# A change to a kernel

A Trainium2 kernel in raw Bass. Each change is traced through the code before it is run; then its result is given, and at the end why.

## The inputs

From the reference program:

~~~python
D_MODEL = 1024
BATCH = 1
SEQ = 512
DEPTH = 1
D_MIX = D_MODEL
D_RET = D_MIX // 2
D_POOL = D_MIX - D_RET
RET_HEADS = 8
RET_HEAD_DIM = D_RET // RET_HEADS
RET_CHUNK = 128
ROPE_BASE = 10000.0
POOL_WINDOWS = (2, 4, 8, 16)
POOL_GROUPS = len(POOL_WINDOWS)
POOL_GROUP_DIM = D_POOL // POOL_GROUPS
D_IN_PROJ = 4 * D_RET + D_POOL
N_EXPERTS = 32
TOP_K = 4
D_EXPERT = D_MODEL
SWIGLU_LIMIT = 7.0
SWIGLU_ALPHA = 1.702
PLE_DIM = 256
NORM_EPS = 1e-5
GN_EPS = 1e-5
CHUNK = 64
ROPE_THETA = 10000.0
RMS_EPS = 1e-6
NEG_INF = -1e30
A_HEADS = 8
A_HEAD_DIM = 64
A_WIDTH = A_HEADS * A_HEAD_DIM
IDX_HEADS = 8
IDX_DIM = 64
IDX_ROPE_DIM = 32
TOPK_MAX = 256
SPARSE_Q_BLOCK = 32
B_HEADS = 8
B_NOPE_DIM = 64
B_ROPE_DIM = 32
B_QK_DIM = B_NOPE_DIM + B_ROPE_DIM
B_V_DIM = 64
B_WIDTH = B_HEADS * B_V_DIM
Q_LORA = 384
KV_LORA = 256
DENSE_Q_BLOCK = 128
D_MIX_2 = A_WIDTH + B_WIDTH
_drawn_inputs = setup_inputs
def setup_inputs(seed=0):
    out = dict(first_inputs(seed))
    for name, value in second_inputs(seed + 1).items():
        if name != "x":
            out[name + "_2"] = value
    return out
def setup_inputs(seed=0):
    import zlib
    import numpy as np
    out = dict(_drawn_inputs(seed))
    spreads = {}
    factors = {'expert_b_gate_up': 5.548,
     'expert_b_down': 6.203,
     'norm_ple_w': 8.0,
     'norm_gain_2': 6.672,
     'a_q_norm_2': 8.0,
     'a_k_norm_2': 8.0,
     'b_q_latent_norm_2': 8.0,
     'b_kv_latent_norm_2': 8.0,
     'b_q_norm_2': 8.0,
     'b_k_norm_2': 8.0}
    for name, (base, spread) in spreads.items():
        noise = np.random.default_rng([zlib.crc32(name.encode()), seed]).standard_normal(out[name].shape)
        drawn = base * np.exp(spread * noise) if base else spread * noise
        out[name] = __import__('jax').numpy.asarray(drawn.astype(out[name].dtype))
    for name, factor in factors.items():
        out[name] = (out[name] * factor).astype(out[name].dtype)
    return out
~~~

## The kernel

This version passes the check below. Parts that the changes do not touch are left out, as marked.

~~~python
from contextlib import ExitStack
import numpy as np
import concourse.bass as bass
from concourse import mybir
F32 = mybir.dt.float32
F32R = mybir.dt.float32r
BF16 = mybir.dt.bfloat16
I32 = mybir.dt.int32
U32 = mybir.dt.uint32
ALU = mybir.AluOpType
ACT = mybir.ActivationFunctionType
X = mybir.AxisListType.X
ds = bass.ds
P = 128
S, D = 512, 1024
NT = S // P
KD = D // P
HEADS, DH = 8, 64
D_RET = HEADS * DH
WINDOWS = (2, 4, 8, 16)
PAD = max(WINDOWS)
E, TOPK = 32, 4
LIMIT, ALPHA = 7.0, 1.702
PLE = 256
NITEM = 48
EPS1, EPS2 = 1e-5, 1e-6
NEG = -1e30
TAKEN = -3e38
KEEP = 128
Q_LORA, KV_LORA = 384, 256
DQ_B = 96
HALF_A, HALF_I = DH // 2, 16
C_QA, C_KA, C_VA, C_GA, C_QI = 0, 512, 1024, 1536, 2048
C_KI, C_WI, C_CQ, C_CKV, C_KR, C_GB = 2560, 2624, 2632, 3016, 3272, 3304
# ... lines 35 to 37 left out
INDEX_TURN = (2, 2)
INDEX_SCORES = ((2, 3), (3, 0), (3, 0), (3, 1), (3, 2), (3, 3))
T_IX, T_QA, T_KA, T_LAT, T_B = 0, 5, 9, 13, 18
TWO_PI = 2 * np.pi
PI_A = 6.28125
PI_B = float(np.float32(np.floor((TWO_PI - PI_A) * 2 ** 21) / 2 ** 21))
PI_C = float(np.float32(TWO_PI - PI_A - PI_B))
ROUND = 12582912.0
class Cols:
    def __init__(self, **widths):
        self.at, self.n = {}, 0
        for name, w in widths.items():
            self.at[name] = (self.n, self.n + w)
            self.n += w
CONST = Cols(ident=P, causal=S, ustrict=P, ones=P, chunkbias=S, cos_a=NT * HALF_A, sin_a=NT * HALF_A,
             cos_i=NT * HALF_I, sin_i=NT * HALF_I, gq=NT * HEADS, gk=NT * HEADS, invw=4 * PAD,
             invfreq=HALF_A, iota32=E, iota48=NITEM, pmod=1, tok=NT)
SMALL = Cols(g_mix=KD, gn_w=4, pool_scale=4, g_ple=KD, gain2=KD, bq_lat=3, bkv_lat=2, router_b=E,
# ... lines 56 to 83 left out
def build_program(nc, d):
    ctx = ExitStack()
    with ctx:
        def sb(name, shape, dt=F32):
            return ctx.enter_context(nc.sbuf_tensor("sb_" + name, shape, dt))
        def sem(name):
            return ctx.enter_context(nc.semaphore(name))
        def dram(name, shape, dt=F32):
            return nc.dram_tensor("scratch_" + name, shape, dt, kind="Internal").ap()
# ... lines 93 to 95 left out
        wbuf = sb("wbuf", [P, 2, KD * 512])
# ... lines 97 to 101 left out
        xrows = sb("xrows", [P, NT * D])
# ... lines 103 to 110 left out
        bank = [ctx.enter_context(nc.psum_tensor(f"bank{i}", [P, 512], F32)) for i in range(8)]
        C = {k: cst[:, a:b] for k, (a, b) in CONST.at.items()}
        M = {k: sml[:, a:b] for k, (a, b) in SMALL.at.items()}
# ... lines 114 to 117 left out
        def stat(n, dt=F32):
            a = taken[0]
            taken[0] += n
            assert taken[0] <= 512
            v = st[:, a:a + n]
            return v if dt == F32 else v.bitcast(dt)
# ... lines 124 to 155 left out
        sin1 = scr[:, 128:256].rearrange("p (t f) -> p t f", t=NT)
        ang = scr[:, 256:384]
        turns = scr[:, 384:512]
        ctmp = scr[:, 512:640]
        yzero = scr[:, 1024:1024 + D]
        onehot = scr[:, 0:512].rearrange("p (a e) -> p a e", e=E)
        prod = scr[:, 512:1024].rearrange("p (a e) -> p a e", e=E)
        cmp48 = scr[:, 1024:1024 + NITEM * E].rearrange("p (i e) -> p i e", e=E)
        route = scr[:, 2560:3072]
        logits = route[:, 0:128].rearrange("p (t e) -> p t e", e=E)
        member = route[:, 128:256].rearrange("p (t e) -> p t e", e=E)
        gdense = route[:, 256:384].rearrange("p (t e) -> p t e", e=E)
        nblk, incl, base = route[:, 384:416], route[:, 416:448], route[:, 448:480]
        more = route[:, 480:512]
        gT = xrows[0:E, 0:S]
        bdown = wbuf[0:E, 0, 3072:4096]
        braw = wbuf[0:E, 0, 0:2048]
        bparts = grow[0:96, :].bitcast(BF16)
        bpart2 = wbuf[0:E, 1, 0:1024].bitcast(BF16)
        bpart3 = wbuf[0:E, 1, 1024:2048].bitcast(BF16)
        gu_w = [ring[:, c * 2048:(c + 1) * 2048] for c in range(8)]
        dn_w = [ring[:, 16384 + c * 2048:16384 + (c + 1) * 2048].rearrange("p (j n) -> p j n", j=2) for c in range(4)]
        xg, gate_s, up_s, sig_s = (xrows[:, i * 1024:(i + 1) * 1024] for i in range(4))
        y_s = scr[:, 2048:3072]
        def part(name, n, at, words):
            return nc.alloc_sbuf_tensor_at("sb_" + name, [P, n], F32R, offset=at + 4 * words)
        x_hi = part("x_hi", KD * S, xcols_at, 0)[:, :].rearrange("p (k s) -> p k s", k=KD)
        x_lo = part("x_lo", NT * D, xrows_at, 0)[:, :].rearrange("p (t n) -> p t n", t=NT)
        dense_hi = [[part(f"dense_hi{b}{i}", 1024, ring_at, at + i * 1024) for i in range(2)]
                    for b, at in enumerate((12288, NT * D_IN2))]
        dense_lo = [[part(f"dense_lo{b}{i}", 1024, ring_at, at + 2048 + i * 1024) for i in range(2)]
                    for b, at in enumerate((12288, NT * D_IN2))]
        w_hi = [part("w_hi0", 2048, wbuf_at, 0), part("w_hi1", 2048, wbuf_at, 2048), part("w_hi2", 2048, xcols_at, 2048)]
        w_lo = [part("w_lo0", 2048, wbuf_at, 4096), part("w_lo1", 2048, wbuf_at, 6144), part("w_lo2", 2048, h_at, 0)]
        xgT_hi, xgT_lo = part("xgT_hi", 1024, xcols_at, 0), part("xgT_lo", 1024, xcols_at, 1024)
        actT_hi, actT_lo = part("actT_hi", 1024, scr_at, 0), part("actT_lo", 1024, scr_at, 1024)
# ... lines 192 to 210 left out
        krow = xcols[:, 5 * S + 768:5 * S + 1536]
        kbT = xrows[:, :].rearrange("p (a s) -> p a s", a=HEADS)
        sS = [scr[:, i * 512:(i + 1) * 512] for i in range(3)]
        index_acc = [scr[:, 0:512], scr[:, 512:1024], ring[:, o2 + 8704:o2 + 9216]]
# ... lines 215 to 218 left out
        def out_gate(g):
            c = (C_GA, C_GB)[g // 4]
            return pr2[:, g % 4, c:c + 512]
        def qbT(hd):
            return pr2[:, hd, C_KA:C_KA + S] if hd < 4 else qiT[:, hd - 4, :]
# ... lines 224 to 226 left out
        h_dram = dram("h", [S, D])
# ... lines 228 to 244 left out
        h_half_st = sem("h_half_st")
# ... lines 246 to 266 left out
        rows_st = sem("rows_st")
# ... lines 268 to 273 left out
        gT_done = sem("gT_done")
        gT_ev = sem("gT_ev")
        bd_ld = sem("bd_ld")
        bd_done = sem("bd_done")
        bd_ev = sem("bd_ev")
        braw_ld = sem("braw_ld")
        bsplit = sem("bsplit")
        bp_ld = sem("bp_ld")
# ... lines 282 to 287 left out
        w_hi_rdy = sem("w_hi_rdy")
        w_lo_rdy = sem("w_lo_rdy")
        w_used = sem("w_used")
# ... lines 291 to 345 left out
        norm_T = sem("norm_T")
# ... lines 347 to 350 left out
        gu_ld = [sem(f"gu_ld{i}") for i in range(8)]
        dn_ld = [sem(f"dn_ld{i}") for i in range(4)]
        plain_cols = [sem(f"plain_cols{i}") for i in range(2)]
        x_ld = [sem(f"x_ld{i}") for i in range(NT)]
        SQ = {"mix": 0, "moe": 1, "ple": 2, "fin": 3, "two": 4}
        NORM = {"mix": 0, "moe": 1, "ple": 2, "two": 3}
        B_MIX, B_POOL, B_RET, B_PLE, B_TWO, B_OUT = 0, 8, 12, 16, 24, 32
        block = ctx.enter_context(nc.Block())
        def in_cols(ap, n, w=512):
            return ap[:, n * 512:n * 512 + w].rearrange("(k p) n -> p k n", p=P)
        IN_ORDER = (0, 1, 4, 2, 3)
        chunks = [(in_cols(d["w_in"], n), 8, 512) for n in IN_ORDER]
        chunks += [(in_cols(d["w_out"], n), 8, 512) for n in range(2)]
        L_PLE = len(chunks)
# ... lines 365 to 369 left out
        L_UQ = len(chunks)
# ... lines 371 to 374 left out
        def dense_no(L):
            return L if L < L_UQ else L - 2
        def step_used(m):
            return 7 * (m // 4) + (m % 4 + 1 if m % 4 < 3 else 7)
        def result_done(q, t):
            return 7 * q + 4 + t
        def step_chunk(m):
            q = m // 4
            L = q if q < L_UQ else q + 2
            return L, int(L >= L_IN2), chunks[L][2]
        def chunk_used(L):
            if L in (L_UQ, L_UQ + 1):
                return (qb_done if L == L_UQ else kv_done), NT
            return dense_lo_rdy, 4 * (dense_no(L) + 1)
        def wview(L):
            _, k, w = chunks[L]
            return wbuf[:, L % 2, 0:k * w].rearrange("p (k n) -> p k n", k=k)
        @block.sync
        def _(sp):
            def load_chunk(L):
                if L >= 2:
                    used, n = chunk_used(L - 2)
                    sp.wait_ge(used, n)
                sp.dma_start(wview(L), chunks[L][0]).then_inc(w_ld[L % 2], 16)
            sp.wait_ge(x_ld[NT - 1], 16)
            for L in range(L_PLE):
                load_chunk(L)
            sp.wait_ge(dense_lo_rdy, 4 * L_PLE)
            sp.dma_start(braw, d["expert_b_gate_up"]).then_inc(braw_ld, 16)
            sp.dma_start(bdown, d["expert_b_down"]).then_inc(bd_ld, 16)
            def load_gu(e, c):
                sp.dma_start(gu_w[c], d["expert_w_gate_up"][ds(e, 1), c * P:(c + 1) * P, :].rearrange("o p n -> p (o n)")
                             ).then_inc(gu_ld[c], 16)
            def load_dn(e, c):
                sp.dma_start(dn_w[c], d["expert_w_down"][ds(e, 1), c * 256:(c + 1) * 256, :]
                             .rearrange("o (j p) n -> p (o j) n", p=P)).then_inc(dn_ld[c], 16)
            sp.wait_ge(wo_ev, 8)
            for c in range(8):
                load_gu(0, c)
            for c in range(4):
                load_dn(0, c)
            sp.wait_ge(item_rdy, 1)
            last = sp.value_load(last_item[0:1, 0:1], min_val=E - 1, max_val=NITEM - 2)
            e1 = sp.value_load(item_ei[0:1, 1:2], min_val=0, max_val=E - 1)
            for c in range(8):
                sp.wait_ge(w_lo_rdy, c + 1)
                load_gu(e1, c)
            with sp.Fori(1, last) as i:
                e_next = sp.value_load(item_ei[0:1, ds(i + 1, 1)], min_val=0, max_val=E - 1)
                for c in range(8):
                    sp.wait_ge(w_lo_rdy, 12 * i + (c - 3))
                    load_gu(e_next, c)
                e = sp.value_load(item_ei[0:1, ds(i, 1)], min_val=0, max_val=E - 1)
                for c in range(4):
                    sp.wait_ge(w_lo_rdy, 12 * i + (c + 5))
                    load_dn(e, c)
            e_last = sp.value_load(item_ei[0:1, ds(last, 1)], min_val=0, max_val=E - 1)
            for c in range(4):
                sp.wait_ge(w_lo_rdy, 12 * last + (c + 5))
                load_dn(e_last, c)
            sp.wait_ge(w_lo_rdy, 12 * last + 10)
            sp.dma_start(p_rows, d["p"].rearrange("(t p) n -> p t n", p=P)).then_inc(p_ld, 16)
            sp.dma_start(plew, d["ple_proj_w"].rearrange("(k p) n -> p k n", p=P)).then_inc(plew_ld, 16)
            sp.wait_ge(w_used, 12 * last + 12)
            sp.dma_start(h[:, 0:2, :], h_dram[0:2 * P, :].rearrange("(t p) n -> p t n", p=P)).then_inc(h_half_ld, 16)
            sp.wait_ge(yg_ld[NT - 1], 16 * TOPK)
            load_chunk(L_PLE)
            load_chunk(L_PLE + 1)
            for L in range(L_IN2, L_OUT2):
                load_chunk(L)
            sp.wait_ge(h_st, 16)
            sp.wait_ge(silu_rdy, 8)
            sp.dma_start(h[:, :, :], h_dram.rearrange("(t p) n -> p t n", p=P)).then_inc(h_ld, 16)
            for L in range(L_OUT2, len(chunks)):
                load_chunk(L)
        @block.tensor
        def _(pe):
            def to_cols(first, src, b0):
                for k in range(KD):
                    b = bank[b0 + k % 4]
                    if k >= 4:
                        pe.wait_ge(lo_ev, first + k - 3)
                    for t in range(NT):
                        mm = pe.transpose(b[:, t * P:(t + 1) * P], src(k, t), ident)
                    mm.then_inc(cols_done, 1)
            def norm_to_cols(n, first):
                pe.wait_ge(norm_rows, NT * (NORM[n] + 1))
                to_cols(first, lambda k, t: xr[:, t, k * P:(k + 1) * P], 4)
                pe.wait_ge(lo_ev, first + KD)
            def chunk_ready(L):
                pe.wait_ge(w_ld[L % 2], 16 * (L // 2 + 1))
            def dense_rows(L, lhs, t, b, cols=None):
                wv = wview(L)
                k_n, w = wv.shape[1], wv.shape[2]
                a, z = cols or (0, w)
                for k in range(k_n):
                    mm = pe.matmul(b[:, 0:z - a], lhs[:, k, t * P:(t + 1) * P], wv[:, k, a:z],
                                   start=(k == 0), stop=(k == k_n - 1))
                return mm
# ... lines 474 to 516 left out
            def scores(hd):
                a, lo = hd // 2, 64 * (hd % 2)
                for j in range(NT):
                    n = 4 * hd + j
                    if n >= 4:
                        pe.wait_ge(sc_ev, n - 3)
                    pe.matmul(bank[j][:, 0:S - j * P], qkT[lo:lo + 64, 1, a, j * P:(j + 1) * P],
                              qkT[lo:lo + 64, 0, a, j * P:S], start=True, stop=True).then_inc(sc_done, 1)
            def values(hd):
                pe.wait_ge(sc_ev, 4 * hd + 4)
                for i in range(NT):
                    for j in range(i + 1):
                        mm = pe.matmul(bank[4 + i][:, hd * DH:(hd + 1) * DH], scT[:, hd % 2, j, i * P:(i + 1) * P],
                                       proj[:, j, 2 * D_RET + hd * DH:2 * D_RET + (hd + 1) * DH],
                                       start=(j == 0), stop=(j == i))
                return mm
# ... lines 533 to 554 left out
            for k in range(KD):
# ... lines 556 to 558 left out
                for t in range(NT):
                    mm = pe.transpose(b[:, t * P:(t + 1) * P], xr[:, t, k * P:(k + 1) * P], ident)
                mm.then_inc(norm_T, 1)
            pe.wait_ge(plain_cols[0], 4)
            pe.wait_ge(plain_cols[1], 4)
# ... lines 564 to 579 left out
            for t in range(NT):
                mm = pe.transpose(bank[3][0:E, t * P:(t + 1) * P], gdense[:, t, :], ident)
            mm.then_inc(gT_done, 1)
            pe.wait_ge(gT_ev, 1)
            pe.wait_ge(bd_ld, 16)
            for n in range(2):
                for t in range(NT):
                    if n:
                        pe.wait_ge(bd_ev, t + 1)
                    pe.matmul(bank[4 + t][:, :], gT[:, t * P:(t + 1) * P], bdown[:, n * 512:(n + 1) * 512],
                              start=True, stop=True).then_inc(bd_done, 1)
            def item_T(i):
                pe.wait_ge(xg_ld, 16 * i + 16)
                for k in range(KD):
                    mm = pe.transpose(bank[6 + k // 4][:, k % 4 * P:(k % 4 + 1) * P], xg[:, k * P:(k + 1) * P], ident)
                mm.then_inc(xgT_done, 1)
            def act_T(i):
                pe.wait_ge(act_rdy, i + 1)
                for k in range(KD):
                    mm = pe.transpose(bank[6 + k // 4][:, k % 4 * P:(k % 4 + 1) * P], up_s[:, k * P:(k + 1) * P], ident)
                mm.then_inc(actT_done, 1)
            def three_passes(outs, hi, lo, w_h, w_l, first, last):
                for a, w, start, stop in ((hi, w_h, first, False), (hi, w_l, False, False), (lo, w_h, False, last)):
                    for n, b in enumerate(outs):
                        mm = pe.matmul(b[:, :], a, w[:, n * 512:(n + 1) * 512], start=start, stop=stop)
                return mm
            def gate_up(i, m, turn, mid=None):
                pe.wait_ge(xgT_ev, i + 1)
                for c in range(KD):
                    pe.wait_ge(w_lo_rdy, m + (c + 1))
                    three_passes(bank[0:4], xgT_hi[:, c * P:(c + 1) * P], xgT_lo[:, c * P:(c + 1) * P],
                                 w_hi[(c + turn) % 3], w_lo[(c + turn) % 3], c == 0, False).then_inc(w_used, 1)
                    if c == 3 and mid:
                        mid()
                pe.wait_ge(sel_rdy, i + 1)
                for n in range(4):
                    mm = pe.matmul(bank[n][:, :], sel_e[:, :], bparts[:, n * 512:(n + 1) * 512], start=False, stop=True)
                mm.then_inc(gu_done, 1)
            def down(i, m, turn):
                pe.wait_ge(actT_ev, i + 1)
                pe.wait_ge(y_free, i + 1)
                for c in range(4):
                    pe.wait_ge(w_lo_rdy, m + (c + 1))
                    for j in range(2):
                        k = 2 * c + j
                        mm = three_passes(bank[4:6], actT_hi[:, k * P:(k + 1) * P], actT_lo[:, k * P:(k + 1) * P],
                                          w_hi[(c + turn) % 3][:, j * D:(j + 1) * D], w_lo[(c + turn) % 3][:, j * D:(j + 1) * D],
                                          k == 0, k == KD - 1)
                    mm.then_inc(w_used, 1)
            pe.wait_ge(bd_ev, 8)
            pe.wait_ge(place_rdy, 1)
            last = pe.value_load(last_item[0:1, 0:1], min_val=E - 1, max_val=NITEM - 2)
            item_T(0)
            pe.wait_ge(bp_ld, 32)
            pe.wait_ge(bsplit, 3)
            gate_up(0, 0, 0)
# ... lines 636 to 669 left out
            norm_to_cols("two", B_TWO)
            def turn(n, blk):
                b = bank[4 + n % 2]
                if n >= 2:
                    pe.wait_ge(turn_ev, n - 1)
                for t in range(NT):
                    mm = pe.transpose(b[:, t * P:(t + 1) * P], blk[:, t, :], ident)
                mm.then_inc(turn_done, 1)
            def index_scores(q):
                for u in range(4 * q, 4 * q + 4):
                    t, hd = 1 + u // HEADS, u % HEADS
                    lo = 64 * (hd % 2)
                    if u >= 2:
                        pe.wait_ge(ix_relu, u - 1)
                    pe.matmul(bank[6 + u % 2][:, 0:P * (t + 1)], qiT[lo:lo + 64, hd // 2, t * P:(t + 1) * P],
                              kiT[lo:lo + 64, 0:P * (t + 1)], start=True, stop=True).then_inc(ix_done, 1)
            def turn_qk(w):
                pe.wait_ge(qa_rdy, w + 1)
                for b in range(4):
                    turn((T_QA, T_KA)[w] + b, pr2[:, :, w * 512 + b * P:w * 512 + (b + 1) * P])
# ... lines 690 to 711 left out
            def turn_heads(t, w):
                pe.wait_ge(qb_rdy, 2 * t + w + 1)
                pe.wait_ge(k_ev, t + 1)
                for half in range(2):
                    n = T_B + 4 * t + 2 * w + half
                    pe.wait_ge(turn_ev, n - 1)
                    for a in range(4):
                        hd = 4 * half + a
                        mm = pe.transpose(bank[6 + half][0:DQ_B, a * P:(a + 1) * P],
                                          (qrow, krow)[w][:, hd * DQ_B:(hd + 1) * DQ_B], ident)
                    mm.then_inc(turn_done, 1)
# ... lines 723 to 736 left out
            def unit(u):
                att, t, hd = u // 32, u // 8 % 4, u % 8
                return att, t, hd, P * (t + 1)
# ... lines 740 to 752 left out
            def at_T(u):
                att, t, hd, w = unit(u)
                pe.wait_ge(at_exp, u + 1)
                if u >= 2:
                    pe.wait_ge(pT2_ev, u - 1)
                for j in range(t + 1):
                    mm = pe.transpose(bank[2 + u % 2][:, j * P:(j + 1) * P], sS[u % 3][:, j * P:(j + 1) * P], ident)
                mm.then_inc(pT2_done, 1)
            def at_values(u):
                att, t, hd, w = unit(u)
                pe.wait_ge(pT2_ev, u + 1)
                g = u // 8
                if hd == 0 and g:
                    pe.wait_ge(o_ev, g)
                for j in range(t + 1):
                    v = pr2[:, j, (C_VA, C_QI)[att] + hd * DH:(C_VA, C_QI)[att] + (hd + 1) * DH]
                    mm = pe.matmul(bank[4][:, hd * DH:(hd + 1) * DH], sPT[u % 2][:, j, :], v,
                                   start=(j == 0), stop=(j == t))
                mm.then_inc(pv_done, 1)
# ... lines 772 to 781 left out
            to_cols(B_OUT, lambda k, t: pr2[:, t, (C_QA + k * P if k < 4 else C_CQ + (k - 4) * P):][:, 0:P], 0)
            pe.wait_ge(lo_ev, B_OUT + KD)
            for n in range(2):
                for step in range(4):
                    dense_step(L_OUT2 + n, step, bank[4 * (1 - n):4 * (1 - n) + 4])
        @block.scalar
        def _(act):
            def copy(out, in_, scale=1.0):
                return nc.scalar.activation(out, in_, ACT.Copy, scale=scale)
            def squares(n, rdy):
                for t in range(NT):
                    act.wait_ge(*rdy(t))
                    ins = nc.scalar.activation(xr[:, t, :], h[:, t, :], ACT.Square, accum_out=sumsq[:, t:t + 1])
                    ins.then_inc(norm_sq, 1)
            def high_part(n, k, b, gain=1.0):
                act.wait_ge(cols_done, n + 1)
                copy(x_hi[:, k, :], b[:, :], gain).then_inc(hi_ev, 1)
            def high_parts(first, b0, gain=None):
                for k in range(KD):
                    high_part(first + k, k, bank[b0 + k % 4], gain[:, k:k + 1] if gain is not None else 1.0)
            def cast_dense(m):
                L, b, w = step_chunk(m)
                if m % 4 == 0:
                    act.wait_ge(w_ld[L % 2], 16 * (L // 2 + 1))
                if m >= 2:
                    act.wait_ge(dense_done, step_used(m - 2))
                copy(dense_hi[b][m % 2][:, 0:2 * w].rearrange("p (k n) -> p k n", k=2),
                     wview(L)[:, 2 * (m % 4):2 * (m % 4) + 2, :]).then_inc(dense_hi_rdy, 1)
# ... lines 810 to 824 left out
            for j, n in enumerate(IN_ORDER):
                for step in range(4):
                    if j < 4 and step == 3:
                        for t in range(NT):
                            act.wait_ge(dense_done, result_done(j, t))
                            dst = uT[:, t, PAD:] if n == 4 else proj[:, t, n * 512:(n + 1) * 512]
                            copy(dst, bank[4 * (j % 2) + t][:, :]).then_inc(proj_ev, 1)
                    if (j, step) == (1, 0):
                        act.wait_ge(trig_in, 1)
# ... lines 834 to 840 left out
            for n in range(8):
                act.wait_ge(qkT_done, n + 1)
                copy(qkT[:, n // 4, n % 4, :], bank[4 * (1 - n // 4) + n % 4][:, :]).then_inc(qkT_ev, 1)
            for g in range(4):
                high_part(B_POOL + g, 4 + g, bank[g], M["pool_scale"][:, g:g + 1])
# ... lines 846 to 853 left out
                cast_dense(m)
            squares("moe", lambda t: (wo_ev, NT + t + 1))
            act.wait_ge(norm_rows, 2 * NT)
            act.dma_start(xn_dram.rearrange("(t p) n -> p t n", p=P), xr).then_inc(rows_st, 16)
            for k in range(0, KD, 2):
                act.wait_ge(norm_T, k + 1)
                copy(xc[:, k, :], bank[4 + k % 4][:, :]).then_inc(plain_cols[0], 1)
            act.wait_ge(bsplit, 3)
            act.dma_start(bparts[32:64, :], bpart2).then_inc(bp_ld, 16)
            act.dma_start(bparts[64:96, :], bpart3).then_inc(bp_ld, 16)
            act.wait_ge(gexp_in, 1)
            for t in range(NT):
                ins = nc.scalar.activation(gates[:, t * 4:(t + 1) * 4], top8[:, t * 8:t * 8 + 4], ACT.Exp,
                                           bias=negv0[:, t:t + 1], accum_out=gsum[:, t:t + 1])
            act.drain().then_inc(gexp, 1)
            act.wait_ge(gT_done, 1)
            act.wait_ge(rows_st, 16)
            copy(gT, bank[3][0:E, :]).then_inc(gT_ev, 1)
            act.wait_ge(bd_ev, 8)
            act.dma_start(h_dram[0:2 * P, :].rearrange("(t p) n -> p t n", p=P), h[:, 0:2, :]).then_inc(h_half_st, 16)
            def chunk_src(c):
                return gu_w[c] if c < 8 else dn_w[c - 8].rearrange("p j n -> p (j n)")
            def cast_w(i, c, m, turn):
                act.wait_ge((gu_ld + dn_ld)[c], 16 * i + 16)
                if not isinstance(m, int) or m >= 3:
                    act.wait_ge(w_used, m - 2)
                copy(w_hi[(c + turn) % 3][:, :], chunk_src(c)).then_inc(w_hi_rdy, 1)
            def cols_hi(i, done, ev, dst):
                act.wait_ge(done, i + 1)
                copy(dst[:, 0:512], bank[6][:, :])
                copy(dst[:, 512:1024], bank[7][:, :])
                act.drain().then_inc(ev, 1)
            def sigmoid(i):
                act.wait_ge(g_rdy, i + 1)
                nc.scalar.activation(sig_s, gate_s, ACT.Sigmoid, scale=ALPHA).then_inc(sig_rdy, 1)
            def store_y(i, used):
                act.wait_ge(w_used, used)
                copy(y_s[:, 0:512], bank[4][:, :])
                copy(y_s[:, 512:1024], bank[5][:, :])
                act.drain().then_inc(y_free, 1)
                act.dma_start(y_dram[ds(i * P, P), :], y_s).then_inc(y_st, 16)
            def item(i):
                m = 12 * i - 4
                for c in range(3):
                    cast_w(i, c, m + c, 2)
                if not isinstance(i, int):
                    store_y(i - 2, 12 * i - 4)
                for c in range(3, 7):
                    cast_w(i, c, m + c, 2)
                cols_hi(i - 1, actT_done, actT_hi_ev, actT_hi)
                cast_w(i, 7, m + 7, 2)
                for c in (8, 9, 10):
                    cast_w(i - 1, c, m + c, 2)
                cols_hi(i + 1, xgT_done, xgT_hi_ev, xgT_hi)
                sigmoid(i)
                cast_w(i - 1, 11, m + 11, 2)
                if not isinstance(i, int):
                    act.wait_ge(y_st, 16 * i - 16)
            act.nop().then_inc(y_free, 1)
            act.wait_ge(item_rdy, 1)
            last = act.value_load(last_item[0:1, 0:1], min_val=E - 1, max_val=NITEM - 2)
            for c in range(3):
                cast_w(0, c, c, 0)
            cols_hi(0, xgT_done, xgT_hi_ev, xgT_hi)
            for c in range(3, 8):
                cast_w(0, c, c, 0)
            cols_hi(1, xgT_done, xgT_hi_ev, xgT_hi)
            sigmoid(0)
            item(1)
            with act.Fori(2, last + 1) as i:
                item(i)
            for c in (8, 9):
                cast_w(last, c, 12 * last + c, 0)
            store_y(last - 1, 12 * last + 8)
            cols_hi(last, actT_done, actT_hi_ev, actT_hi)
            for c in (10, 11):
                cast_w(last, c, 12 * last + c, 0)
            act.wait_ge(y_st, 16 * last)
            store_y(last, 12 * last + 12)
# ... lines 933 to 935 left out
            for k in range(2):
                act.wait_ge(pT_done, k + 1)
                copy(p_cols[:, k, :], bank[k][:, :]).then_inc(pT_ev, 1)
            for g in range(8):
                act.wait_ge(pp_done, g + 1)
                copy(pproj[:, g, :], bank[g % 4][:, :]).then_inc(pp_ev, 1)
            squares("ple", lambda t: (combined, t + 1))
            cast_dense(28)
# ... lines 944 to 961 left out
            act.wait_ge(norm_rows, NT * (NORM["two"] + 1))
            act.dma_start(h_dram.rearrange("(t p) n -> p t n", p=P), h[:, :, :]).then_inc(h_st, 16)
            high_parts(B_TWO, 4, M["gain2"])
            def turned(n, dst, gain=1.0):
                act.wait_ge(turn_done, n + 1)
                copy(dst, bank[4 + n % 2][:, :], gain).then_inc(turn_ev, 1)
            def index_relu(q):
                for u in range(4 * q, 4 * q + 4):
                    t = 1 + u // HEADS
                    act.wait_ge(ix_done, u + 1)
                    if u >= 2:
                        act.wait_ge(ix_acc, u - 1)
                    nc.scalar.activation(ix_rel[u % 2][:, 0:P * (t + 1)], bank[6 + u % 2][:, 0:P * (t + 1)], ACT.Relu
                                         ).then_inc(ix_relu, 1)
            def projected(j):
                n = IN2_ORDER[j]
                w = min(512, D_IN2 - n * 512)
                for t in range(NT):
                    act.wait_ge(dense_done, result_done(dense_no(L_IN2 + j), t))
                    copy(pr2[:, t, n * 512:n * 512 + w], bank[t][:, 0:w]).then_inc(pr2_ev, 1)
            def squares_qk(w):
                act.wait_ge(pr2_ev, 4 * (IN2_ORDER.index(w) + 1))
                nc.scalar.activation(hspill[:, 0:2048].rearrange("p (t n) -> p t n", t=NT), pr2[:, :, w * 512:(w + 1) * 512],
                                     ACT.Square).then_inc(qk_sq, 1)
# ... lines 986 to 1021 left out
            def turned_heads(t, w):
                for half in range(2):
                    n = T_B + 4 * t + 2 * w + half
                    act.wait_ge(turn_done, n + 1)
                    if w:
                        dst = kbT[:, 4 * half:4 * half + 4, t * P:(t + 1) * P]
                    elif half:
                        dst = qiT[:, :, t * P:(t + 1) * P]
                    else:
                        dst = pr2[:, :, C_KA + t * P:C_KA + (t + 1) * P]
                    copy(dst[0:DQ_B], bank[6 + half][0:DQ_B, :].rearrange("p (a n) -> p a n", a=4)).then_inc(turn_ev, 1)
            def squares_b(n, row):
                if n:
                    act.wait_ge(bsq_used, n)
                nc.scalar.activation(bsq, row.rearrange("p (a n) -> p a n", a=HEADS), ACT.Square).then_inc(bsq_rdy, 1)
            def latent_step(u):
# ... lines 1038 to 1040 left out
                if step == 0 and t < NT:
                    act.wait_ge(qb_done, t + 1)
                    copy(qrow[:, 0:512], bank[6][:, :])
                    copy(qrow[:, 512:768], bank[7][:, 0:256]).then_inc(qb_ev, 1)
                    act.wait_ge(qb_ev, t + 1)
                    squares_b(2 * t, qrow)
# ... lines 1047 to 1061 left out
            def unit(u):
                t = u // 8 % 4
                return t, P * (t + 1)
            def exponentials(u):
                t, w = unit(u)
                act.wait_ge(at_s, u + 1)
                nc.scalar.activation(sS[u % 3][:, 0:w], sS[u % 3][:, 0:w], ACT.Exp, bias=nmax[:, u % 4:u % 4 + 1],
                                     scale=-1.0, accum_out=rs_all[:, u % 16:u % 16 + 1]).then_inc(at_exp, 1)
            def at_copy(u):
                t, w = unit(u)
                act.wait_ge(pT2_done, u + 1)
                if u >= 2:
                    act.wait_ge(pv_done, u - 1)
                copy(sPT[u % 2][:, 0:t + 1, :], bank[2 + u % 2][:, 0:w].rearrange("p (j n) -> p j n", j=t + 1)
                     ).then_inc(pT2_ev, 1)
# ... lines 1077 to 1095 left out
        def _(dve):
            v = nc.vector
            D_ = dve.drain
            asked = [0]
            def ask_rsqrt():
                asked[0] += 1
                dve.drain().then_inc(sums_rdy, 1)
            def get_rsqrt():
                dve.wait_ge(rstd_rdy, asked[0])
            def rsqrt_mean():
                ask_rsqrt()
                get_rsqrt()
            def by_tile(n, apply):
                base = NT * SQ[n]
                dve.wait_ge(norm_sq, base + 1)
                ask_rsqrt()
                for t in range(NT):
                    rdy = asked[0]
                    if t + 1 < NT:
                        dve.wait_ge(norm_sq, base + t + 2)
                        ask_rsqrt()
                    dve.wait_ge(rstd_rdy, rdy)
                    apply(t)
            def norm_to_rows(n, gain=None):
                def apply(t):
                    if gain is None:
                        ins = v.tensor_scalar(xr[:, t, :], h[:, t, :], rstd[:, t:t + 1], None, ALU.mult)
                    else:
                        ins = v.scalar_tensor_tensor(out=xr[:, t, :], in0=h[:, t, :], scalar=rstd[:, t:t + 1],
                                                     in1=gain, op0=ALU.mult, op1=ALU.mult)
                    ins.then_inc(norm_rows, 1)
                by_tile(n, apply)
            def rest(n, k, b, gain=None):
                dve.wait_ge(hi_ev, n + 1)
                src = b[:, :].rearrange("p (t n) -> p t n", t=NT)
                out = x_lo[:, :, k * P:(k + 1) * P]
                hi = x_hi[:, k, :].bitcast(F32).rearrange("p (t n) -> p t n", t=NT)
                if gain is None:
                    ins = v.tensor_tensor(out, src, hi, ALU.subtract)
                else:
                    ins = v.scalar_tensor_tensor(out=out, in0=src, scalar=gain, in1=hi, op0=ALU.mult, op1=ALU.subtract)
                ins.then_inc(lo_ev, 1)
            def rests(first, b0, gain=None):
                for k in range(KD):
                    rest(first + k, k, bank[b0 + k % 4], gain[:, k:k + 1] if gain is not None else None)
            def rest_dense(m):
                L, b, w = step_chunk(m)
                if m % 4 == 0:
                    dve.wait_ge(w_ld[L % 2], 16 * (L // 2 + 1))
                dve.wait_ge(dense_hi_rdy, m + 1)
                if m >= 2:
                    dve.wait_ge(dense_done, step_used(m - 2))
                hi, lo = (a[b][m % 2][:, 0:2 * w].rearrange("p (k n) -> p k n", k=2) for a in (dense_hi, dense_lo))
                v.tensor_tensor(lo, wview(L)[:, 2 * (m % 4):2 * (m % 4) + 2, :], hi.bitcast(F32), ALU.subtract
                                ).then_inc(dense_lo_rdy, 1)
            def rope(x1, x2, cos, sin, t):
                v.tensor_tensor(t[0], x1, cos, ALU.mult)
                v.tensor_tensor(t[1], x2, sin, ALU.mult)
                v.tensor_tensor(t[2], x2, cos, ALU.mult)
                v.tensor_tensor(t[3], x1, sin, ALU.mult)
                D_()
                v.tensor_tensor(x1, t[0], t[1], ALU.subtract)
                return v.tensor_tensor(x2, t[2], t[3], ALU.add)
            def over(ap, axis, n):
                u = ap.unsqueeze(axis)
                shape = list(u.shape)
                shape[axis] = n
                return u.to_broadcast(shape)
# ... lines 1164 to 1235 left out
            for t in range(NT):
                v.tensor_tensor(yc[t], y[t], over(mu[:, t * 8:(t + 1) * 8], 2, DH), ALU.subtract).then_inc(gn_mid, 1)
            for t in range(NT):
                dve.wait_ge(gn_sq, t + 1)
# ... lines 1240 to 1261 left out
            for k in range(1, KD, 2):
                dve.wait_ge(norm_T, k + 1)
                v.tensor_copy(xc[:, k, :], bank[4 + k % 4][:, :]).then_inc(plain_cols[1], 1)
            dve.wait_ge(braw_ld, 16)
# ... lines 1266 to 1308 left out
            D_()
            v.tensor_scalar(last_item, incl[:, E - 1:E], 1.0, None, ALU.subtract)
            v.tensor_tensor(base, incl, nblk, ALU.subtract)
            v.tensor_tensor(cmp48, over(incl, 1, NITEM), over(C["iota48"], 2, E), ALU.is_le)
            D_()
# ... lines 1314 to 1326 left out
            v.tensor_copy(tok_i, C["tok"])
            D_()
            v.tensor_copy(slot_u, slotf)
            D_()
            v.tensor_scalar(place_u, slot_u, 7, None, ALU.logical_shift_right)
            v.tensor_scalar(idx8[:, 0:16], slot_u, P - 1, None, ALU.bitwise_and)
            D_()
            v.tensor_copy(placef, place_u)
            v.tensor_copy(slotf, idx8[:, 0:16])
            D_()
            v.scalar_tensor_tensor(out=placef, in0=slotf, scalar=float(NITEM), in1=placef, op0=ALU.mult, op1=ALU.add)
            D_()
            v.tensor_copy(place_u, placef)
            dve.drain().then_inc(place_rdy, 1)
            dve.drain().then_inc(item_rdy, 1)
            for g in range(8):
                n, t = g // 4, g % 4
                dve.wait_ge(bd_done, g + 1)
                hv = h[:, t, n * 512:(n + 1) * 512]
                v.tensor_tensor(hv, hv, bank[4 + t][:, :], ALU.add).then_inc(bd_ev, 1)
            def pick(i):
                v.tensor_scalar(sel_e[:, :], item_e[0:96, ds(i, 1)].to_broadcast([96, P]), C["pmod"][0:96, :], None,
                                ALU.is_equal).then_inc(sel_rdy, 1)
            def rest_w(i, c, m, turn):
                dve.wait_ge((gu_ld + dn_ld)[c], 16 * i + 16)
                dve.wait_ge(w_hi_rdy, m + 1)
                if not isinstance(m, int) or m >= 3:
                    dve.wait_ge(w_used, m - 2)
                src = gu_w[c] if c < 8 else dn_w[c - 8].rearrange("p j n -> p (j n)")
                v.tensor_tensor(w_lo[(c + turn) % 3][:, :], src, w_hi[(c + turn) % 3][:, :].bitcast(F32), ALU.subtract).then_inc(w_lo_rdy, 1)
            def cols_lo(i, hi_ev, ev, hi, lo):
                dve.wait_ge(hi_ev, i + 1)
                for n in range(2):
                    cut = slice(n * 512, (n + 1) * 512)
                    v.tensor_tensor(lo[:, cut], bank[6 + n][:, :], hi[:, cut].bitcast(F32), ALU.subtract)
                dve.drain().then_inc(ev, 1)
            def clamp(i):
                dve.wait_ge(gu_done, i + 1)
                for n in range(4):
                    pair = bank[n][:, :].rearrange("p (n two) -> p n two", two=2)
                    v.tensor_scalar(gate_s[:, n * 256:(n + 1) * 256].unsqueeze(2), pair[:, :, 0:1], LIMIT, None, ALU.min)
                dve.drain().then_inc(g_rdy, 1)
                for n in range(4):
                    pair = bank[n][:, :].rearrange("p (n two) -> p n two", two=2)
                    v.tensor_scalar(up_s[:, n * 256:(n + 1) * 256].unsqueeze(2), pair[:, :, 1:2], LIMIT, -LIMIT, ALU.min, ALU.max)
                dve.drain().then_inc(gu_ev, 1)
            def up_times_gate():
                v.scalar_tensor_tensor(out=up_s, in0=up_s, scalar=1.0, in1=gate_s, op0=ALU.add, op1=ALU.mult)
            def times_sigmoid(i):
                dve.wait_ge(sig_rdy, i + 1)
                v.tensor_tensor(up_s, up_s, sig_s, ALU.mult).then_inc(act_rdy, 1)
            pick(0)
            last = dve.value_load(last_item[0:1, 0:1], min_val=E - 1, max_val=NITEM - 2)
            dve.wait_ge(h_half_st, 16)
            dve.wait_ge(bp_ld, 32)
            for c in range(3):
                rest_w(0, c, c, 0)
            cols_lo(0, xgT_hi_ev, xgT_ev, xgT_hi, xgT_lo)
            for c in range(3, 8):
                rest_w(0, c, c, 0)
            clamp(0)
            cols_lo(1, xgT_hi_ev, xgT_ev, xgT_hi, xgT_lo)
            pick(1)
            with dve.Fori(1, last + 1) as i:
                m = 12 * i - 4
                rest_w(i, 0, m, 2)
                up_times_gate()
                rest_w(i, 1, m + 1, 2)
                D_()
                times_sigmoid(i - 1)
                for c in range(2, 6):
                    rest_w(i, c, m + c, 2)
                cols_lo(i - 1, actT_hi_ev, actT_ev, actT_hi, actT_lo)
                for c in (6, 7):
                    rest_w(i, c, m + c, 2)
                for c in (8, 9, 10):
                    rest_w(i - 1, c, m + c, 2)
                clamp(i)
                cols_lo(i + 1, xgT_hi_ev, xgT_ev, xgT_hi, xgT_lo)
                pick(i + 1)
                rest_w(i - 1, 11, m + 11, 2)
            up_times_gate()
            D_()
            times_sigmoid(last)
            for c in (8, 9):
                rest_w(last, c, 12 * last + c, 0)
            cols_lo(last, actT_hi_ev, actT_ev, actT_hi, actT_lo)
            for c in (10, 11):
                rest_w(last, c, 12 * last + c, 0)
            def combine(t):
                dve.wait_ge(yg_ld[t], 16 * TOPK)
                for a in range(4 * t, 4 * t + 4):
                    ins = v.scalar_tensor_tensor(out=h[:, t, :], in0=ygat[:, a, :], scalar=gates[:, a:a + 1], in1=h[:, t, :],
                                                 op0=ALU.mult, op1=ALU.add)
                    if a % 4 < 3:
                        D_()
                ins.then_inc(combined, 1)
            def ask_norm(t):
                dve.wait_ge(norm_sq, NT * SQ["ple"] + t + 1)
                ask_rsqrt()
            def ple_rows(t):
                get_rsqrt()
                v.tensor_scalar(xr[:, t, :], h[:, t, :], rstd[:, t:t + 1], None, ALU.mult).then_inc(norm_rows, 1)
# ... lines 1430 to 1442 left out
            def gated(g):
                n, t = g // 4, g % 4
                hv = h[:, t, n * 512:(n + 1) * 512]
                dve.wait_ge(plg_sig, g + 1)
                v.tensor_tensor(pproj[:, g, :], pproj[:, g, :], gate_sig[t], ALU.mult)
                D_()
                v.tensor_tensor(hv, hv, pproj[:, g, :], ALU.add).then_inc(ple_ev, 1)
# ... lines 1450 to 1458 left out
            def final(t):
                v.scalar_tensor_tensor(out=h[:, t, :], in0=h[:, t, :], scalar=rstd[:, t:t + 1], in1=grow[:, :],
                                       op0=ALU.mult, op1=ALU.mult).then_inc(final_rdy, 1)
# ... lines 1462 to 1472 left out
            def index_heads():
                rope(xk[:, :, 0:16], xk[:, :, 16:32], ci, si, k4)
                rope(xi[:, :, :, 0:16], xi[:, :, :, 16:32], over(ci, 2, HEADS), over(si, 2, HEADS), i4)
                v.tensor_scalar(wi_s.rearrange("p (t a) -> p t a", t=NT), pr2[:, :, C_WI:C_WI + 8], float((64 * 8) ** -0.5), None, ALU.mult)
                v.tensor_copy(ki2[:, :, 0:64], xk)
                v.tensor_copy(ki2[:, :, 64:128], xk)
                dve.drain().then_inc(ix_rdy, 1)
                v.tensor_copy(selbias[:, 0, 0:P], C["chunkbias"][:, S - P:S])
# ... lines 1481 to 1536 left out
            def latent_norms():
                for j, (c, n) in enumerate(((C_CQ, Q_LORA), (C_CKV, KV_LORA))):
                    x = pr2[:, :, c:c + n]
                    v.tensor_tensor(x, x, over(lat_sum[:, j * NT:(j + 1) * NT], 2, n), ALU.mult).then_inc(lat_rdy, 1)
# ... lines 1541 to 1574 left out
            def head_rows(w):
                return (qrow, krow)[w].rearrange("p (a n) -> p a n", a=HEADS)
            def sum_squares(t, w):
                dve.wait_ge(bsq_rdy, 2 * t + w + 1)
                v.tensor_reduce(mu[:, 8 * w:8 * w + 8], bsq, X, ALU.add).then_inc(bsq_used, 1)
                ask_rsqrt()
            def turn_row(t, w):
                r = head_rows(w)
                rope(r[:, :, 64:80], r[:, :, 80:96], over(ci[:, t, :], 1, HEADS), over(si[:, t, :], 1, HEADS), brot
                     ).then_inc(qb_rdy, 1)
                D_()
# ... lines 1586 to 1603 left out
            def at_mask(u):
                att, t = u // 32, u // 8 % 4
                w = P * (t + 1)
                dve.wait_ge(at_done, u + 1)
                if u >= 3:
                    dve.wait_ge(pT2_done, u - 2)
                bias = selbias[:, t, 0:w] if att == 0 else C["chunkbias"][:, S - w:S]
                v.tensor_tensor_reduce(sS[u % 3][:, 0:w], bank[(0, 1, 5)[u % 3]][:, 0:w], bias, -float((DH, DQ_B)[att]) ** -0.5, 3e38,
                                       ALU.add, ALU.min, nmax[:, u % 4:u % 4 + 1])
                dve.drain().then_inc(at_s, 1)
# ... lines 1614 to 1648 left out
        def _(pool):
            g_ = nc.gpsimd
            D_ = pool.drain
            done, means = [0], [0]
            def rsqrt_mean(out, sums, n, eps):
                done[0] += 1
                pool.wait_ge(sums_rdy, done[0])
                g_.tensor_scalar(out, sums, 1.0 / n, eps, ALU.mult, ALU.add).then_inc(mean_rdy, 1)
                means[0] += 1
                pool.wait_ge(mean_rdy, means[0])
                g_.tensor_tensor(out, out, minus_half[:, 0:out.shape[1]], ALU.pow).then_inc(rstd_rdy, 1)
# ... lines 1660 to 1668 left out
            def rsqrt_tiles(eps):
                for t in range(NT):
                    rsqrt_mean(rstd[:, t:t + 1], sumsq[:, t:t + 1], D, eps)
# ... lines 1672 to 1677 left out
            for g, w in enumerate(WINDOWS):
# ... lines 1679 to 1687 left out
                D_()
                g_.tensor_tensor(uT[:, g, PAD:], mean[:, PAD:], uT[:, g, PAD:], ALU.subtract).then_inc(pooled, 1)
                D_()
            for t in range(NT):
# ... lines 1692 to 1700 left out
            pool.wait_ge(idx_ld, 16)
            pool.wait_ge(rows_st, 16)
            pool.wait_ge(gT_ev, 1)
            pool.wait_ge(bd_done, 8)
            def gather(i):
                g_.tensor_copy(idx_cur, idx_all[:, ds(i, 1)])
                D_()
                pool.indirect_dma_start(out=xg, out_offset=None, in_=xn_dram[:, :],
                                        in_offset=bass.IndirectOffsetOnAxis(ap=idx_cur.bitcast(U32), axis=0)
                                        ).then_inc(xg_ld, 16)
# ... lines 1711 to 1754 left out
INPUTS = ("x", "p", "positions", "w_in", "w_out", "pool_w", "norm_moe_w", "router_w", "expert_w_gate_up",
          "expert_b_gate_up", "expert_w_down", "expert_b_down", "ple_gate_w", "ple_proj_w", "final_norm_w",
          "w_in_2", "w_uq_2", "w_ukv_2", "w_out_2", "small", "constants")
def kernel(**inputs):
# ... lines 1759 to 1761 left out
    def cols(v):
        return v.reshape(-1, P).T
    def rows(v):
        return np.broadcast_to(v.reshape(1, -1), (P, v.size))
# ... lines 1766 to 1780 left out
    for name in INPUTS:
        v = np.ascontiguousarray(one[name])
        arrays["in_" + name] = v
        args[name] = nc.dram_tensor("in_" + name, v.shape, mybir.dt.from_np(v.dtype), kind="ExternalInput").ap()
    args["out"] = nc.dram_tensor("out_rows", (S, D), F32, kind="ExternalOutput").ap()
# ... lines 1786 to 1789 left out
~~~

## The check

Each version is built for the chip and then run in the instruction-level simulator with its race detector on. The run must end, and the outputs must be finite and agree with the reference within bounds. A version can fail by a data race, a semaphore race, a deadlock, NaN or inf, wrong values, a read of memory that it has not written, or a refusal by the build. The simulator fills memory that was never written with NaN and refuses most reads of bytes that still belong to an earlier tile.

## Change 1, to the kernel above

~~~diff
--- before.py
+++ after.py
@@ -168,7 +168,7 @@
         nblk, incl, base = route[:, 384:416], route[:, 416:448], route[:, 448:480]
         more = route[:, 480:512]
         gT = xrows[0:E, 0:S]
-        bdown = wbuf[0:E, 0, 3072:4096]
+        bdown = xrows[0:E, D:2 * D]
         braw = wbuf[0:E, 0, 0:2048]
         bparts = grow[0:96, :].bitcast(BF16)
         bpart2 = wbuf[0:E, 1, 0:1024].bitcast(BF16)
@@ -401,7 +401,6 @@
                 load_chunk(L)
             sp.wait_ge(dense_lo_rdy, 4 * L_PLE)
             sp.dma_start(braw, d["expert_b_gate_up"]).then_inc(braw_ld, 16)
-            sp.dma_start(bdown, d["expert_b_down"]).then_inc(bd_ld, 16)
             def load_gu(e, c):
                 sp.dma_start(gu_w[c], d["expert_w_gate_up"][ds(e, 1), c * P:(c + 1) * P, :].rearrange("o p n -> p (o n)")
                              ).then_inc(gu_ld[c], 16)
@@ -413,6 +412,9 @@
                 load_gu(0, c)
             for c in range(4):
                 load_dn(0, c)
+            sp.wait_ge(rows_st, 16)
+            sp.wait_ge(norm_T, KD)
+            sp.dma_start(bdown, d["expert_b_down"]).then_inc(bd_ld, 16)
             sp.wait_ge(item_rdy, 1)
             last = sp.value_load(last_item[0:1, 0:1], min_val=E - 1, max_val=NITEM - 2)
             e1 = sp.value_load(item_ei[0:1, 1:2], min_val=0, max_val=E - 1)
@@ -866,11 +868,6 @@
                 ins = nc.scalar.activation(gates[:, t * 4:(t + 1) * 4], top8[:, t * 8:t * 8 + 4], ACT.Exp,
                                            bias=negv0[:, t:t + 1], accum_out=gsum[:, t:t + 1])
             act.drain().then_inc(gexp, 1)
-            act.wait_ge(gT_done, 1)
-            act.wait_ge(rows_st, 16)
-            copy(gT, bank[3][0:E, :]).then_inc(gT_ev, 1)
-            act.wait_ge(bd_ev, 8)
-            act.dma_start(h_dram[0:2 * P, :].rearrange("(t p) n -> p t n", p=P), h[:, 0:2, :]).then_inc(h_half_st, 16)
             def chunk_src(c):
                 return gu_w[c] if c < 8 else dn_w[c - 8].rearrange("p j n -> p (j n)")
             def cast_w(i, c, m, turn):
@@ -878,6 +875,13 @@
                 if not isinstance(m, int) or m >= 3:
                     act.wait_ge(w_used, m - 2)
                 copy(w_hi[(c + turn) % 3][:, :], chunk_src(c)).then_inc(w_hi_rdy, 1)
+            for c in range(2):
+                cast_w(0, c, c, 0)
+            act.wait_ge(gT_done, 1)
+            act.wait_ge(rows_st, 16)
+            copy(gT, bank[3][0:E, :]).then_inc(gT_ev, 1)
+            act.wait_ge(bd_ev, 8)
+            act.dma_start(h_dram[0:2 * P, :].rearrange("(t p) n -> p t n", p=P), h[:, 0:2, :]).then_inc(h_half_st, 16)
             def cols_hi(i, done, ev, dst):
                 act.wait_ge(done, i + 1)
                 copy(dst[:, 0:512], bank[6][:, :])
@@ -912,8 +916,7 @@
             act.nop().then_inc(y_free, 1)
             act.wait_ge(item_rdy, 1)
             last = act.value_load(last_item[0:1, 0:1], min_val=E - 1, max_val=NITEM - 2)
-            for c in range(3):
-                cast_w(0, c, c, 0)
+            cast_w(0, 2, 2, 0)
             cols_hi(0, xgT_done, xgT_hi_ev, xgT_hi)
             for c in range(3, 8):
                 cast_w(0, c, c, 0)
@@ -1339,6 +1342,16 @@
             v.tensor_copy(place_u, placef)
             dve.drain().then_inc(place_rdy, 1)
             dve.drain().then_inc(item_rdy, 1)
+            def rest_w(i, c, m, turn):
+                dve.wait_ge((gu_ld + dn_ld)[c], 16 * i + 16)
+                dve.wait_ge(w_hi_rdy, m + 1)
+                if not isinstance(m, int) or m >= 3:
+                    dve.wait_ge(w_used, m - 2)
+                src = gu_w[c] if c < 8 else dn_w[c - 8].rearrange("p j n -> p (j n)")
+                v.tensor_tensor(w_lo[(c + turn) % 3][:, :], src, w_hi[(c + turn) % 3][:, :].bitcast(F32), ALU.subtract).then_inc(w_lo_rdy, 1)
+            dve.wait_ge(bp_ld, 32)
+            for c in range(2):
+                rest_w(0, c, c, 0)
             for g in range(8):
                 n, t = g // 4, g % 4
                 dve.wait_ge(bd_done, g + 1)
@@ -1347,13 +1360,6 @@
             def pick(i):
                 v.tensor_scalar(sel_e[:, :], item_e[0:96, ds(i, 1)].to_broadcast([96, P]), C["pmod"][0:96, :], None,
                                 ALU.is_equal).then_inc(sel_rdy, 1)
-            def rest_w(i, c, m, turn):
-                dve.wait_ge((gu_ld + dn_ld)[c], 16 * i + 16)
-                dve.wait_ge(w_hi_rdy, m + 1)
-                if not isinstance(m, int) or m >= 3:
-                    dve.wait_ge(w_used, m - 2)
-                src = gu_w[c] if c < 8 else dn_w[c - 8].rearrange("p j n -> p (j n)")
-                v.tensor_tensor(w_lo[(c + turn) % 3][:, :], src, w_hi[(c + turn) % 3][:, :].bitcast(F32), ALU.subtract).then_inc(w_lo_rdy, 1)
             def cols_lo(i, hi_ev, ev, hi, lo):
                 dve.wait_ge(hi_ev, i + 1)
                 for n in range(2):
@@ -1378,9 +1384,7 @@
             pick(0)
             last = dve.value_load(last_item[0:1, 0:1], min_val=E - 1, max_val=NITEM - 2)
             dve.wait_ge(h_half_st, 16)
-            dve.wait_ge(bp_ld, 32)
-            for c in range(3):
-                rest_w(0, c, c, 0)
+            rest_w(0, 2, 2, 0)
             cols_lo(0, xgT_hi_ev, xgT_ev, xgT_hi, xgT_lo)
             for c in range(3, 8):
                 rest_w(0, c, c, 0)
~~~

### Trace

1. The diff, hunk by hunk.
- `bdown` moves from `wbuf[0:E, 0, 3072:4096]` to `xrows[0:E, D:2 * D]`: 32 partitions, words 1024..2047.
- SP drops the early `bdown` load and issues it after the `gu`/`dn` loads, behind `rows_st` 16 and `norm_T` 8; it increments `bd_ld`.
- ACT runs `cast_w(0, 0)` and `cast_w(0, 1)` before the `gT` copy and the half store of `h`; only c = 2 stays in the old place.
- DVE defines `rest_w` earlier, moves the `bp_ld` wait and runs c = 0, 1 before the eight bias adds; c = 2 stays after `h_half_st`.

2. Old contents of the new `bdown` bytes. They belong to `xr[0:32, 1, :]`. Can the load overwrite rows still being read? The printed readers are the `xn_dram` store, completed at `rows_st` 16, and the PE transposes, where `mm.then_inc(norm_T, 1)` fires once per k, for 8. TensorE matmuls complete in program order, so 8 covers all 32 transposes. The writer `norm_to_rows` is covered, since ACT waits `norm_rows` 2*NT before the store. Earlier `x_lo` reads in that buffer precede `wo_ev` 8, which SP also waited on.

3. Later contents. `gate_s` is `xrows[:, 1024:2048]`, the same words. Its first writer is `clamp(0)`, after DVE has waited for `bd_done` 8, hence after the last matmul that reads `bdown`. `gT` takes words 0..511, disjoint. The gather into `xg` takes 0..1023, and Pool waits for `bd_done` 8 anyway. Operand legality: both matmul operands are F32 in SBUF, on partitions 0..31, giving 512 output columns in one bank; the DMA goes DRAM to SBUF with matching [32, 1024].

4. ACT's early writes. `w_hi[0]` is wbuf words 0..2047, `w_hi[1]` 2048..4095. `braw` lies in `w_hi[0]`. Could DVE still be splitting it? ACT passed `act.wait_ge(bsplit, 3)` and then ships `bpart2` and `bpart3`, so value 3 has to stand for the finished third part, the last product of `braw`. The split's own lines are left out; nothing printed contradicts this. `w_hi[1]` held old `bdown`, now gone. The w_out chunks 5 and 6 there were last read by `rest_dense`; SP waits `dense_lo_rdy` 28 before the `braw` load, and that load feeds the split. Ordered.

5. DVE's early writes. `w_lo[0]` is words 4096..6143, exactly `bpart2` and `bpart3` (1024 words each). The two DMAs read them until `bp_ld` is 32, and that wait stands before the first `rest_w`. Both DMAs share one semaphore, but 32 is their full sum. `w_lo[1]`, 6144..8191, has no printed user but chunk 5. The third slot is different: `w_lo[2]` sits on `h` words 0..2047 and `w_hi[2]` in xcols. Both c = 2 steps remain late, the DVE one behind `h_half_st` 16.

6. Is there a cycle? ACT now needs `gu_ld[0]` and `gu_ld[1]` at 16 before `gT_ev`. SP issues these after `wo_ev` 8, which depends on nothing later. DVE needs `w_hi_rdy` 1 and 2 before the adds; ACT produces both before waiting on `gT_done`. PE needs `gT_ev` and `bd_ld`; SP reaches `bd_ld` with `norm_T` 8 and `rows_st`, both earlier than PE's and ACT's waits. Then PE gives `bd_done` 1..4, DVE gives `bd_ev` 1..4, and n = 1 follows to 8. ACT stores half of `h`, DVE passes `h_half_st`. Pool gathers after `bd_done` 8. No ring.

7. Counts. m = 0, 1, 2 give `w_hi_rdy` 1, 2, 3 and `w_lo_rdy` 1, 2, 3 as before; m < 3 skips `w_used`, and m = 3 waits for 1. `load_gu(e1, 0)` waits `w_lo_rdy` 1, which follows both reads of `gu_w[0]`, so raising `gu_ld[0]` to 32 meets no open wait for 16. In the loop at i = 2, m = 20 is unchanged; the tail too.

8. Same-engine neighbours. `rest_w(0, 0)` reads `w_hi` behind ACT's semaphore and follows a DVE drain; the adds touch `h` and banks 4..7, disjoint from wbuf. On ACT, `gexp` is signalled by a drain before the casts, so its consumers are not delayed. `cast_w` and `chunk_src` are defined before the new calls, and so is `rest_w`.

9. Weighing: no fault emerged. The riskiest new access is ACT's copy over `braw`, closed by `act.wait_ge(bsplit, 3)`; next is the `bdown` load over `xr`, closed by `sp.wait_ge(norm_T, KD)` with `rows_st`. Residual doubt lies in left-out aliases of wbuf or xrows. The forecast is a pass.

Verdict before the run: it passes the check (chance of passing: 87 in 100).

### Result

The version passed the check.

## Why change 1 passed

A near version failed with a data race:

~~~text
RaceCondition: Single-core race (core 0)
WRITE(sb_xrows) without proper synchronization with prior op READ(sb_xrows) which is PE instruction #870, but this WRITE is only synchronized with PE instructions through #868. The current op is SDMA packets on HWDGE queue of SP (qSPDynamicHW) engines 0,1,2,3,4,5,6,7,8,9,10,11,12,13,14,15 (#20 on engine 0).
Prior Instruction I-1379 :  PE Matmult out=[dt.float32@bank4_set+128:[[512, 128], [1, 128]]] in=[dt.float32@sb_cst_set:[[2037, 128], [1, 128]], dt.float32@sb_xrows_set+1024:[[4096, 128], [1, 128]]] start_tensor_calc=True stop_tensor_calc=True is_transpose=True tile_size=(128, 128) tile_position=(0, 0) 
[cut]
~~~

From that version to this one:

~~~diff
--- before.py
+++ after.py
@@ -414,4 +414,5 @@
                 load_dn(0, c)
             sp.wait_ge(rows_st, 16)
+            sp.wait_ge(norm_T, KD)
             sp.dma_start(bdown, d["expert_b_down"]).then_inc(bd_ld, 16)
             sp.wait_ge(item_rdy, 1)
~~~

The riskiest move puts `bdown` on `xrows[0:E, D:2 * D]`, the rows `xr[0:32, 1, :]` that PE still transposes into banks, from which ACT and DVE fill `xc`. `sp.wait_ge(rows_st, 16)` proves that ACT's store to `xn_dram` has read them, but not that PE's transposes have. `sp.wait_ge(norm_T, KD)` covers PE: each `mm.then_inc(norm_T, 1)` sits on the last of four transposes, so 8 covers all 32, since the Trainium skill's TensorE page has matmuls complete in program order.

The near version differs by that one wait. Its message names a WRITE to `sb_xrows` on SP's HWDGE queue against PE instruction #870, a transpose reading `sb_xrows_set+1024` into `bank4_set+128`. That is k = 0, t = 1, word 1024, the first word of the new `bdown`. The write was ordered with PE only through #868. The rule is in the message: a write needs an ordering with each prior read of its bytes.

Later, `gate_s` reuses these words, but DVE writes it in `clamp(0)` after waiting for `bd_done` 8. The early casts are held by `act.wait_ge(bsplit, 3)` over `braw`, and the early `rest_w` by `dve.wait_ge(bp_ld, 32)` over `bpart2` and `bpart3`. In the kernel before the change `bdown` lay in `wbuf` and its load waited on `dense_lo_rdy`, so no transpose read its bytes.

On a chip. No chip run of this version is shown, and a pass in the simulator leaves that open.

The trace in hindsight. The forecast was right. Step 2 decided it, naming both waits over the `xr` rows; the near run confirms the PE half. Step 4 is false in "The w_out chunks 5 and 6 there": `wview` uses `L % 2`, so only chunk 6 lies in words 0..4095, chunk 5 in 4096..8191. Step 5 is false in "has no printed user but chunk 5": chunks 1 and 3 used that half too, as do later odd chunks. Neither affects the ordering, since `dense_lo_rdy` 28 covers all seven chunks. Step 4 rested on left-out lines for what `bsplit` 3 marks, and step 9 left unseen aliases open; the pass settles both for the simulator only.

To carry over. When a DMA target moves onto a buffer with several readers on different engines, list each reader and find a wait for each one; a wait for a store's completion says nothing about transposes reading the same rows, unless the engine that issued the store had waited for them before it.
